# A change to a kernel

A Trainium2 kernel in raw Bass. Each change is traced through the code before it is run; then its result is given, and at the end why.

## The inputs

From the reference program:

~~~python
D_MODEL = 1024
BATCH = 1
SEQ = 256
DEPTH = 2
HEAD_DIM = 64
MIX_WIDTH = D_MODEL
DIFF_WIDTH = MIX_WIDTH // 2
DIFF_HEADS = DIFF_WIDTH // (2 * HEAD_DIM)
SWA_WIDTH = MIX_WIDTH - DIFF_WIDTH
SWA_Q_HEADS = SWA_WIDTH // HEAD_DIM
SWA_KV_HEADS = 2
SWA_GROUP = SWA_Q_HEADS // SWA_KV_HEADS
WINDOW = 128
BLOCK = 128
D_FF = ((8 * D_MODEL // 3 + 127) // 128) * 128
ROPE_THETA = 10000.0
ALPHA = (2.0 * DEPTH) ** 0.25
BETA = (8.0 * DEPTH) ** -0.25
LN_EPS = 1e-5
RMS_EPS = 1e-5
DQ = DIFF_HEADS * 2 * HEAD_DIM
DK = DIFF_HEADS * 2 * HEAD_DIM
DV = DIFF_HEADS * 2 * HEAD_DIM
SQ = SWA_Q_HEADS * HEAD_DIM
SK = SWA_KV_HEADS * HEAD_DIM
SV = SWA_KV_HEADS * HEAD_DIM
IN_COLS = DQ + DK + DV + SQ + SK + SV
CHUNK = 64
D_A = D_MODEL // 2
S5_H = 16
S5_G = D_A // S5_H
S5_P = 64
DT_MIN = 1e-3
DT_MAX = 1e-1
D_B = D_MODEL - D_A
POOL_WINDOWS = (2, 4, 8, 16)
POOL_GROUPS = len(POOL_WINDOWS)
POOL_C = D_B // POOL_GROUPS
SB_HEADS = 16
SB_HEAD_DIM = D_MODEL // SB_HEADS
TOP_K = 2
def setup_inputs(seed=0):
    out = dict(first_inputs(seed))
    for name, value in second_inputs(seed + 1).items():
        if name != "x":
            out[name + "_2"] = value
    return out
def setup_inputs(seed=0):
    import zlib
    import numpy as np
    out = dict(_drawn_inputs(seed))
    spreads = {}
    factors = {'swa_sink': 8.0,
     's5_lambda_re_2': 8.0,
     's5_b_im_2': 2.894,
     's5_c_re_2': 2.69,
     's5_c_im_2': 3.368,
     'ln_ffn_g_2': 3.963}
    for name, (base, spread) in spreads.items():
        noise = np.random.default_rng([zlib.crc32(name.encode()), seed]).standard_normal(out[name].shape)
        drawn = base * np.exp(spread * noise) if base else spread * noise
        out[name] = jnp.asarray(drawn.astype(out[name].dtype))
    for name, factor in factors.items():
        out[name] = (out[name] * factor).astype(out[name].dtype)
    return out
~~~

## The kernel

This version passes the check below. Parts that the changes do not touch are left out, as marked.

~~~python
import math
from contextlib import ExitStack, contextmanager
import numpy as np
import concourse.bass as bass
from concourse import mybir
ALU = mybir.AluOpType
ACT = mybir.ActivationFunctionType
F32 = mybir.dt.float32
F32R = mybir.dt.float32r
I32 = mybir.dt.int32
AX_X = mybir.AxisListType.X
P = 128
T = 256
TT = T // P
D = 1024
KD = D // P
DEPTH = 2
# ... lines 18 to 25 left out
HD = 64
SCALE = HD ** -0.5
# ... lines 28 to 30 left out
WINDOW = 128
# ... lines 32 to 44 left out
PAIRS = N_EXPERTS // 2
PAIR_ROUNDS = (PAIRS - 4) // 2
BEFORE_MOE = [2 * DEPTH * FF_UNITS + DEPTH * HYBRID_UNITS + S5_UNITS + PLE_UNITS]
BEFORE_MOE.append(BEFORE_MOE[0] + STICK_UNITS + PLE_UNITS)
N_UNITS = BEFORE_MOE[-1]
STREAM_AT = 16512
PLE = 256
G5, P5, H5 = 32, 64, 16
S5_TILES = G5 * P5 // P
CHUNK = 4
N_CHUNKS = T // CHUNK
POOL_COLS = P + 32
POOL_WINDOWS = (2, 4, 8, 16)
SLOTS = 64
ELSEWHERE = 4096.0
TWO_PI = 2.0 * math.pi
PI_IN = 3.1415925
ROUND = 1.5 * 2.0 ** 23
TP_HI = 6.28125
TP_MID = float(np.float32(TWO_PI - TP_HI) * 1.0)
TP_MID = math.floor((TWO_PI - TP_HI) * 2.0 ** 21) / 2.0 ** 21
TP_LO = TWO_PI - TP_HI - TP_MID
# ... lines 67 to 72 stand in the diff
C_FREQ, C_TIME, C_PAR, C_END = 0, 32, 288, 290
class Tally:
    def __init__(self, engine):
        self.engine, self.n, self.term = engine, {}, {}
    def __call__(self, sem, k=1):
        self.n[id(sem)] = self.n.get(id(sem), 0) + k
        return self.n[id(sem)] + self.term.get(id(sem), 0)
    def ahead(self, sem, k):
        return self.n.get(id(sem), 0) + k + self.term.get(id(sem), 0)
    @contextmanager
    def loop(self, rounds, per_round):
        start = {id(s): self.n.get(id(s), 0) for s, _ in per_round}
        before = dict(self.n)
        with self.engine.Fori(0, rounds) as i:
            self.term = {id(s): i * k for s, k in per_round}
            yield i
        for s, k in per_round:
            assert self.n.get(id(s), 0) - start[id(s)] == k, (s, k, self.n.get(id(s), 0) - start[id(s)])
            self.n[id(s)] = start[id(s)] + rounds * k
        for key, n in self.n.items():
            assert key in start or n == before.get(key), "a semaphore waited for, but not named"
        self.term = {}
def program(nc, a, out):
    with ExitStack() as ctx:
        def sb(name, shape, dt=F32):
            return ctx.enter_context(nc.sbuf_tensor(name, shape, dt))
        def bank(name):
            return ctx.enter_context(nc.psum_tensor(name, [P, 512], F32))
        def sem(name):
            return ctx.enter_context(nc.semaphore(name))
        raw = [sb(f"raw{i}", [P, UNIT]) for i in range(RAW)]
        hi = [sb(f"w_hi{i}", [P, UNIT], F32R) for i in range(RAW)]
        x = sb("x_rows", [P, TT, D])
        xt_hi = sb("xt_hi", [P, KD, T], F32R)
        xt_lo = sb("xt_lo", [P, KD, T], F32R)
        gate_h = sb("gate_h", [P, 2, TT, HALF])
        gate_act, h = gate_h[:, 0], gate_h[:, 1]
# ... lines 110 to 116 stand in the diff
        minus_half = sb("minus_half", [P, 4])
        cst = sb("cst", [P, C_END])
        masks = sb("masks", [P, 2 * TT * HD + TT * T])
        rope = masks[:, 0:2 * TT * HD].rearrange("p (a t d) -> p a t d", a=2, t=TT)
        swa_mask = masks[:, 2 * TT * HD:2 * TT * HD + TT * T].rearrange("p (t c) -> p t c", t=TT)
        causal = sb("causal", [P, P + 1])
        gates = sb("gates", [P, TT, N_EXPERTS])
        small = sb("small", [P, 384])
        params = sb("params", [P, 1064])
        pool_w = sb("pool_w", [P, 4, P])
        rw_hi = sb("rw_hi", [P, KD, N_EXPERTS], F32R)
        rw_lo = sb("rw_lo", [P, KD, N_EXPERTS], F32R)
        before = sb("before", [P, N_EXPERTS, N_EXPERTS])
        half_pi = sb("half_pi", [P, 1])
        position = sb("position", [P, TT], I32)
        work = nc.alloc_sbuf_tensor_at("work", [P, 14336], F32, offset=WORK_AT)
        slot_mem = nc.alloc_sbuf_tensor_at("slot_mem", [P, 13600], F32R, offset=WORK_AT)
        lo = [nc.alloc_sbuf_tensor_at(f"w_lo{i}", [P, UNIT], F32R, offset=STREAM_AT + 4 * UNIT * i) for i in range(RAW)]
        late = [nc.alloc_sbuf_tensor_at(f"late{i}", [P, UNIT], F32, offset=STREAM_AT + 4 * UNIT * (RAW + i))
                for i in range(RAW)]
# ... lines 137 to 142 stand in the diff
        h_bank = [h_pair[0][:, t, :] for t in range(TT)]
        score = [h_pair[0], y_pair[1]]
        turn_pair = ctx.enter_context(nc.psum_tensor("turn", [P, TT, 512], F32))
        turn_bank = [turn_pair[:, t, :] for t in range(TT)]
        unit_loaded = [sem(f"unit_loaded{i}") for i in range(RAW)]
        hi_ready = sem("hi_ready")
        lo_ready = sem("lo_ready")
# ... lines 150 to 155 stand in the diff
        y_half = sem("y_half")
        gate_ready = sem("gate_ready")
        h_ready = sem("h_ready")
        h_turned = sem("h_turned")
        ht_hi_ready = sem("ht_hi_ready")
        ht_lo_ready = sem("ht_lo_ready")
        var_ready = sem("var_ready")
        rstd_ready = sem("rstd_ready")
        x_ready = sem("x_ready")
        x_turned = sem("x_turned")
        xt_hi_ready = sem("xt_hi_ready")
        xt_lo_ready = sem("xt_lo_ready")
        tile_taken = sem("tile_taken")
        dve_link = sem("dve_link")
        act_link = sem("act_link")
        pool_link = sem("pool_link")
        angles = sem("angles")
        sines = sem("sines")
        x_final = sem("x_final")
        stored = sem("stored")
        lam_sums = sem("lam_sums")
        lam_exps = sem("lam_exps")
# ... lines 178 to 259 left out
        spare = nc.alloc_sbuf_tensor_at("spare", [P, 2 * UNIT], F32, offset=SPARE_AT)
        xt_wide = nc.alloc_sbuf_tensor_at("xt_wide", [P, 2 * UNIT], F32, offset=STREAM_AT + 4 * (2 * RAW * UNIT + TT * D))
        ring = []
        for l, q in enumerate(BEFORE_MOE):
            ring.append([])
            for r in range(MOE_RING):
# ... lines 266 to 268 left out
                ring[l].append(nc.alloc_sbuf_tensor_at(f"wide{l}_{r}", [P, 2 * UNIT], F32, offset=STREAM_AT + 4 * UNIT * a0)
# ... lines 270 to 356 left out
        after = carve(work, 8192 + 8 * ROW, 2, ROW)
# ... lines 358 to 364 left out
        b_nat = masks[:, 2 * TT * HD:2 * TT * HD + 512].rearrange("p (r i h) -> p r i h", r=2, i=S5_TILES)
# ... lines 366 to 377 left out
        lam_in = carve(params, 0, DEPTH, 4, HD)
# ... lines 379 to 411 left out
        tri_ones = swa_mask[:, 0, :]
# ... lines 413 to 420 left out
        turned = carve(work, 6144, 4, 2 * SLOTS)
        ye_hi = carve(slot_mem, 6656, 2, 512)
        ye_lo = carve(slot_mem, 7680, 2, 512)
        spread = carve(slot_mem, 12800, 2, T)
        gate_of = carve(small, 100, 2, 1)
        xt_all = carve(work, 2048, KD, T)
        silu_all = carve(work, 4096, TT, D_EXPERT)
        he_all = carve(work, 5120, TT, D_EXPERT)
        turned_all = carve(work, 6144, 4, T)
        def peeled_splits(j):
            if j <= FF_PEELED:
                return 3 * j + 2 + j // 2, 3 * j + 3 + j // 2, 3 * j + 4 + j // 2 + 2 * (j == FF_PEELED)
            return 3 * j + 5, 3 * j + 6, 3 * j + 7
        @block.gpsimd
        def _(pool):
            seen = Tally(pool)
            def link(ins):
                ins.then_inc(pool_link, 1)
                pool.wait_ge(pool_link, seen(pool_link))
            def load(dst, src, to=const_loaded):
                pool.dma_start(dst, src, allow_slow_non_contiguous=True).then_inc(to, 16)
# ... lines 442 to 450 stand in the diff
            load(position[:, :], a["positions"])
            load(params[:, 0:984], a["packed"])
            load_ln(a["ln_g"][0, 0], a["ln_b"][0, 0])
            pool.memset(minus_half[:, :], -0.5).then_inc(const_made, 1)
            pool.memset(half_pi[:, :], math.pi / 2).then_inc(const_made, 1)
            pool.memset(swa_mask[:, :, :], 0.0).then_inc(pool_link, 1)
            pool.memset(causal[:, 0:P], 0.0).then_inc(pool_link, 1)
            pool.memset(causal[:, P:P + 1], -FAR).then_inc(pool_link, 1)
            pool.memset(before[:, :, :], 1.0).then_inc(pool_link, 1)
            pool.wait_ge(pool_link, seen(pool_link, 4))
            pool.affine_select(out=swa_mask[:, 0, :], in_=swa_mask[:, 0, :], compare_op=ALU.is_ge, fill=FAR,
                               base=WINDOW, pattern=[[-1, T]], channel_multiplier=1).then_inc(const_made, 1)
            pool.affine_select(out=swa_mask[:, 1, :], in_=swa_mask[:, 1, :], compare_op=ALU.is_ge, fill=FAR,
                               base=WINDOW - P, pattern=[[1, T]], channel_multiplier=-1).then_inc(const_made, 1)
            pool.affine_select(out=causal[:, 0:P], in_=causal[:, 0:P], compare_op=ALU.is_gt, fill=FAR, base=0,
                               pattern=[[-1, P]], channel_multiplier=1).then_inc(const_made, 1)
            pool.affine_select(out=before[:, :, :], in_=before[:, :, :], compare_op=ALU.is_gt, fill=0.0, base=0,
                               pattern=[[1, N_EXPERTS], [-1, N_EXPERTS]], channel_multiplier=0).then_inc(const_made, 1)
            def split_low(first, last):
                for n in range(first, last):
                    pool.wait_ge(hi_ready, n + 1)
# ... lines 472 to 474 left out
            def ln_rstd():
                pool.wait_ge(const_made, 7)
                for t in range(TT):
                    pool.wait_ge(var_ready, seen(var_ready))
                    pool.tensor_tensor(rstd[:, t], moments[:, t, 1:2], minus_half[:, 0:1], ALU.pow).then_inc(rstd_ready, 1)
# ... lines 480 to 482 left out
            for l in range(DEPTH):
# ... lines 484 to 489 left out
                pool.tensor_tensor(srs, srs, minus_half[:, 0:1].broadcast_to([P, TT, DIFF_HEADS]), ALU.pow)\
# ... lines 491 to 510 left out
            link(pool.affine_select(out=tri_ones[:, 0:P], in_=tri_ones[:, 0:P], compare_op=ALU.is_ge, fill=0.0,
                                    base=0, pattern=[[1, P]], channel_multiplier=-1))
            pool.affine_select(out=tri_ones[:, 0:P], in_=tri_ones[:, 0:P], compare_op=ALU.not_equal,
                               fill=-ELSEWHERE, base=0, pattern=[[-1, P]], channel_multiplier=1)\
                .then_inc(const_made, 1)
# ... lines 516 to 534 left out
        def _(pe):
# ... lines 536 to 551 left out
            def turn_block(t, b, bank_, src):
                for k in range(4):
                    mm = pe.transpose(turn_bank[bank_][:, k * P:(k + 1) * P],
                                      src[:, t, (4 * b + k) * P:(4 * b + k + 1) * P], ident[:, :])
# ... lines 556 to 563 left out
            def turn_pair(r, get):
                if r >= 2:
                    pe.wait_ge(col_ready, seen(col_ready))
                for m in range(2):
                    for t in range(TT):
                        mm = pe.transpose(turn_bank[r % 2][:, m * T + t * P:m * T + (t + 1) * P], get(2 * r + m, t),
                                          ident[:, :])
# ... lines 571 to 615 left out
            def turn_h(p=False):
# ... lines 617 to 620 left out
                for k in range(2):
                    for t in range(TT):
                        mm = pe.transpose(turn_bank[0][:, k * T + t * P:k * T + (t + 1) * P], h[:, t, k * P:(k + 1) * P],
                                          ident[:, :])
                mm.then_inc(h_turned, 1)
            def turn_half(t, bank_):
                pe.wait_ge(h_ready, seen(h_ready))
                for k in range(2):
                    mm = pe.transpose(bank_[:, k * P:(k + 1) * P], h[:, t, k * P:(k + 1) * P], ident[:, :])
# ... lines 630 to 645 left out
            def s5_weights(j, at):
# ... lines 647 to 661 left out
                else:
# ... lines 663 to 667 left out
                    for q in range(4):
                        mm = pe.transpose(turn_bank[1][:, q * P:(q + 1) * P],
                                          b_w[:, ri, q].rearrange("p k f -> p (k f)"), ident[:, :])
                    mm.then_inc(win_turned, 1)
            def gated(ready, beside=None):
                peeled = FF_PEELED if beside is None else FF_STEPS - 2
                def step(j):
                    if beside is not None:
                        beside(j, 0)
                    tile(h_bank, half=first_half)
# ... lines 678 to 683 left out
                first_tile(h_bank, half=first_half, second=lambda: turn_x(1, ready=ready))
# ... lines 685 to 696 left out
                for u in range(2):
                    gate_up.append(unit(4))
                    mm = four(h_bank[0][:, :], gate_up[u], u, 0)
# ... lines 700 to 710 left out
                for u in range(2):
                    four(h_bank[1][:, :], gate_up[u], u, 1).then_inc(unit_used, 1)
                half_down(before, 1, 1, False, False).then_inc(unit_used, 1)
                turn_half(1, h_bank[0])
                turn_x(0)
                pe.wait_ge(ht_lo_ready, seen(ht_lo_ready))
                half_down(final, 1, 0, False, True).then_inc(y_half, 1)
                half_down(final, 1, 1, False, True).then_inc(unit_used, 1)
            def hybrid(l):
                def scores(i):
                    t = i % 2
                    k_tile = i // 2 if i < 8 else 4 + (i - 8) // 4
                    if i >= 2:
                        pe.wait_ge(exp_ready, 16 * l + i - 1)
                    if i == 1:
                        pe.wait_ge(tile_taken, seen(tile_taken, TT))
                    if i == 8:
                        pe.wait_ge(col_ready, seen(col_ready, 2))
                    for c in range(2):
                        rows = slice(HD * c, HD * c + HD)
                        mm = pe.matmul(score[t][:, c, 0:T], qt1[rows, i // 2, t * P:(t + 1) * P], kt1[rows, k_tile, :],
# ... lines 732 to 739 stand in the diff
                        pe.wait_ge(col_ready, seen.ahead(col_ready, 2))
                    if i < 8:
                        pe.wait_ge(prob_ready, 8 * l + i + 1)
                    else:
                        pe.wait_ge(exp_ready, 16 * l + i + 1)
                    for c in range(1 if i < 8 else 2):
                        src = p1[:, i % 2] if i < 8 else e1[:, i % 2, c]
                        for kt_ in range(2):
                            mm = pe.transpose(turn_bank[i % 2][:, c * T + kt_ * P:c * T + (kt_ + 1) * P],
                                              src[:, kt_ * P:(kt_ + 1) * P], ident[:, :])
                    mm.then_inc(prob_turned, 1)
                def pv(i):
                    t = i % 2
                    if i == 0:
                        pe.wait_ge(tile_taken, seen(tile_taken, TT))
                    if i < 8:
                        pe.wait_ge(pt_ready, seen(pt_ready))
                    else:
                        pe.wait_ge(swa_pt, 8 * l + i - 7)
                    if i in (8, 9):
                        pe.wait_ge(diff_read, TT * l + t + 1)
                    for c in range(1 if i < 8 else 2):
                        if i < 8:
                            cols = slice((i // 2) * P, (i // 2 + 1) * P)
                            dst = y_bank[t][0][:, cols]
                        else:
                            head = 2 * ((i - 8) // 2) + c
                            dst = y_bank[t][0][:, head * HD:(head + 1) * HD]
                            kv = head // (SWA_Q // 2)
                            cols = slice(512 + kv * HD, 512 + (kv + 1) * HD)
# ... lines 770 to 800 left out
                pe.wait_ge(mix_ready, seen(mix_ready))
                turn_block(0, 0, 0, mix)
                pv(15)
                pe.wait_ge(mix_ready, seen(mix_ready))
                turn_block(1, 0, 1, mix)
                pe.wait_ge(xt_lo_ready, seen(xt_lo_ready))
                part(0, 0)
                pe.wait_ge(swa_out, seen(swa_out))
                turn_block(0, 1, 0, mix)
                part(0, 1)
                pe.wait_ge(xt_lo_ready, seen(xt_lo_ready))
                pe.wait_ge(swa_out, seen(swa_out))
                turn_block(1, 1, 1, mix)
                pe.wait_ge(xt_lo_ready, seen(xt_lo_ready))
                part(0, 2)
                part(0, 3)
                pe.wait_ge(xt_lo_ready, seen(xt_lo_ready))
                second_tile(part)
            def stick_breaking():
                banks = [y_bank[t][c] for t in range(TT) for c in range(2)]
                def scores(p):
                    if p >= 1:
# ... lines 823 to 832 stand in the diff
                                           kt2[rows, p, k * P:(k + 1) * P], start=k < t, stop=True)
                    mm.then_inc(scores_ready, 1)
                def turn(p):
                    pe.wait_ge(w_ready, p + 1)
                    for c in range(2):
                        for n, at in enumerate((0, P + 1, 2 * P + 1)):
                            mm = pe.transpose(turn_bank[c][:, n * P:(n + 1) * P], taken[:, p % 2, c, at:at + P], ident[:, :])
                    mm.then_inc(prob_turned, 1)
                def pv(p):
                    if p == 0:
                        pe.wait_ge(tile_taken, seen(tile_taken, 2 * TT))
                    pe.wait_ge(pt_ready, seen(pt_ready))
                    for k in range(2):
                        for c in range(2):
                            head = 2 * p + c
                            at = (p % 2) * T + k * P
                            mm = pe.matmul(banks[p // 2][HD * c:HD * c + HD, at:(p % 2 + 1) * T],
                                           v2[:, k, head * HD:(head + 1) * HD], wt2[:, p % 2, c, 2 * k * P:(k + 2) * P],
                                           start=k == 0, stop=k == 1)
                    mm.then_inc(pv_done, 1)
                for j in range(6):
                    if j == 5:
# ... lines 855 to 882 left out
            def s5_and_pool():
# ... lines 884 to 896 left out
                def states(c):
# ... lines 898 to 902 left out
                    for q in range(4):
                        for ri in range(2):
                            at = (4 * ri + q) * N_CHUNKS
                            mm = pe.matmul(h_bank[c % 2][:, at:at + N_CHUNKS], w_in[:, c, ri, q, :], u_s[:, c, q, :],
                                           start=True, stop=True)
                    mm.then_inc(bu_ready, 1)
                def window_means():
                    pe.wait_ge(row_ready, seen(row_ready, TT))
                    pe.wait_ge(pool_loaded, 16 * 2)
                    for g in range(4):
                        bank_, base = y_bank[g // 2][0], (g % 2) * T
                        rows = [v[:, g * P:(g + 1) * P] for v in ab_row]
                        mm = pe.matmul(bank_[:, base:base + P + 16], rows[0], pool_mat[:, g, 16:POOL_COLS], start=g % 2 == 0,
# ... lines 916 to 918 left out
                        pe.matmul(bank_[:, base + P:base + P + 16], rows[1], pool_mat[:, g, 0:16], start=False, stop=False)
                        mm = pe.matmul(bank_[:, base + P + 16:base + T], rows[1], pool_mat[:, g, 32:P + 16], start=False,
# ... lines 921 to 944 left out
                def gate(w, first, last):
                    for k in range(first, last):
                        pe.wait_ge(xt_lo_ready, seen(xt_lo_ready))
                        for m in range(4):
                            mm = mm3(pe, h_bank[m // 2][:, (m % 2) * T:(m % 2 + 1) * T],
# ... lines 950 to 997 left out
            def before_experts(l):
                def route(t):
                    pe.wait_ge(xt_lo_ready, seen(xt_lo_ready, 2))
                    for k in range(KD):
                        mm = mm3(pe, h_bank[t][:, 0:N_EXPERTS], xt_part(k, t), (rw_hi[:, k, :], rw_lo[:, k, :]),
# ... lines 1003 to 1022 left out
                for at, left, t, start, stop in products:
                    mm = pe.matmul(h_bank[0][:, at * N_EXPERTS:(at + 1) * N_EXPERTS], left, chosen[:, t], start=start,
# ... lines 1025 to 1033 left out
                gather(l, 0, 1, h_bank[1])
# ... lines 1035 to 1053 left out
            def gathered_experts(l):
                gate_bank, up_bank, xe_bank, side_bank = h_bank[0], h_bank[1], turn_bank[0], turn_bank[1]
                def half(b):
                    return slice(SLOTS * b, SLOTS * b + SLOTS)
# ... lines 1058 to 1069 left out
                def turn_weighted(p):
                    pe.wait_ge(weighted_ready[l], seen(weighted_ready[l]))
                    for t in range(TT):
                        mm = pe.transpose(side_bank[:, t * P:(t + 1) * P], weighted[:, p, t, :], ident[:, :])
                        mm.then_inc((moe_used, weighted_turned)[t][l], 1)
                def turn_pair_of(release):
                    pe.wait_ge(he_ready[l], seen(he_ready[l]))
                    for k in range(4):
                        mm = pe.transpose(gate_bank[:, k * P:(k + 1) * P], he[:, k * P:(k + 1) * P], ident[:, :])
# ... lines 1079 to 1134 left out
                pe.transpose(turn_bank[0][:, 0:P], ident[:, :], ident[:, :]).then_inc(moe_used[l], 1)
            def whole_experts(l):
                banks = [(h_bank[0], turn_bank[1]), (h_bank[1], turn_bank[0])]
                def weights(e, s, begun):
                    return (moe_half if e % 2 else moe_pair)(l, s, not begun)[e % 2]
                def expert(e, begun=True, last=False):
# ... lines 1141 to 1154 left out
                    for t in range(TT):
                        for k in range(4):
                            mm = pe.transpose(h_bank[k // 2][:, k % 2 * T + t * P:k % 2 * T + (t + 1) * P],
                                              he_all[:, t, k * P:(k + 1) * P], ident[:, :])
# ... lines 1159 to 1166 left out
                        for c in range(2):
                            for k in range(4):
                                mm = pe.matmul(y_bank[t][c][:, :], turned_all[:, k, t * P:(t + 1) * P],
                                               w[c][:, k, :], start=first and k == 0, stop=last and k == 3)
                                if odd and t == 1 and c == 1 and k == 0:
                                    mm.then_inc(moe_used[l], 1)
                            if t == 0 and last:
                                mm.then_inc(y_half, 1)
                    mm.then_inc(down_done[l], 1)
                for t in range(TT):
                    for k in range(KD):
                        mm = pe.transpose((h_bank + turn_bank)[k // 2][:, k % 2 * T + t * P:k % 2 * T + (t + 1) * P],
                                          x[:, t, k * P:(k + 1) * P], ident[:, :])
                mm.then_inc(x_turned_again[l], 1)
                pe.wait_ge(xt_again[l], 1)
                for e in range(2):
                    expert(e, begun=False)
                with seen.loop(N_EXPERTS // 2 - 2, [(s, 32) for s in moe_loaded] + [(he_ready[l], 2), (turned_ready[l], 2)]):
                    for e in range(2):
                        expert(e)
                for e in range(2):
                    expert(e, last=e == 1)
# ... lines 1189 to 1195 stand in the diff
                gated(None if l == 0 else x_ready)
                hybrid(l)
                gated(x_ready, beside=s5_weights if l == DEPTH - 1 else None)
            for l in range(DEPTH):
                (s5_and_pool, stick_breaking)[l]()
                before_experts(l)
                experts(l)
                if l < DEPTH - 1:
                    turn_x(0)
        @block.scalar
        def _(act):
            seen = Tally(act)
            n = [0]
            def link(ins):
                ins.then_inc(act_link, 1)
                act.wait_ge(act_link, seen(act_link))
            base = [0]
            def split(times=1):
                for _ in range(times):
                    r = n[0] % RAW
                    act.wait_ge(unit_loaded[r], seen(unit_loaded[r], 32))
                    act.activation(hi[r][:, :], raw[r][:, :], ACT.Copy).then_inc(hi_ready, 1)
                    n[0] += 1
            def split_to(k):
                split(base[0] + k - n[0])
            def stage_done(units):
                seen(unit_used, base[0] + units - seen.n.get(id(unit_used), 0))
                base[0] += units
            def wait_units(k):
                act.wait_ge(unit_used, base[0] + k)
            def gated(aside=(), beside=None):
                def silu(t):
                    act.activation(gate_act[:, t], h_bank[t][:, 0:HALF], ACT.Silu).then_inc(gate_ready, 1)
# ... lines 1229 to 1283 left out
                high_half(1, h_bank[0])
# ... lines 1285 to 1300 left out
            def make_lambda():
                act.wait_ge(const_loaded, 16 * N_LOADS)
                act.wait_ge(const_made, 7)
                act.wait_ge(lam_sums, 1)
                act.activation(lam_e, lam_e, ACT.Exp).then_inc(lam_exps, 1)
            def make_rope():
                act.wait_ge(angles, seen(angles))
                act.activation(rope[:, 1], rope[:, 0], ACT.Sin).then_inc(act_link, 1)
                link(act.activation(rot[:, 0, 0:TT * HD].rearrange("p (t d) -> p t d", t=TT), rope[:, 0], ACT.Abs))
                act.wait_ge(act_link, seen(act_link))
                act.activation(rope[:, 0], rot[:, 0, 0:TT * HD].rearrange("p (t d) -> p t d", t=TT), ACT.Sin,
                               bias=half_pi[:, 0:1], scale=-1.0).then_inc(sines, 1)
            def hybrid(l):
# ... lines 1314 to 1322 left out
                def exps(i):
# ... lines 1324 to 1329 left out
                    for c in range(2):
                        head = i // 2 if i < 8 else 2 * ((i - 8) // 2) + c
                        neg, total = (neg_diff[:, b, c], diff_sum[:, b, c]) if i < 8 else (neg_swa[:, b], swa_sum[:, b])
                        ins = act.activation(e1[:, b, c], score[b][:, c, 0:T], ACT.Exp, bias=neg[:, head:head + 1],
# ... lines 1334 to 1352 left out
            def stick_breaking():
                base = 16 * DEPTH
                seen(scores_ready, base)
                seen(prob_turned, base)
                high_xt(1)
                def sigmoids(p):
# ... lines 1359 to 1362 left out
                    act.activation(left[:, b], score[0][:, :, 0:ROW], ACT.Sigmoid, scale=-SCALE).then_inc(left_ready, 1)
                    if p >= 2:
                        act.wait_ge(prob_turned, base + p - 1)
                    act.activation(taken[:, b], score[0][:, :, 0:ROW], ACT.Sigmoid, scale=SCALE).then_inc(taken_ready, 1)
# ... lines 1367 to 1369 left out
                def high_bank(b):
                    act.wait_ge(pv_done, base + 2 * b + 2)
# ... lines 1372 to 1410 left out
            def s5_outputs():
                act.wait_ge(zeros_made, 2)
                act.wait_ge(s5_loaded, 16 * 2)
                for g in range(2):
                    r = slice(P5 * g, P5 * g + P5)
# ... lines 1416 to 1418 left out
            def s5_weights(j, at):
# ... lines 1420 to 1422 left out
                if at == 1:
                    act.wait_ge(k_done, c + 1)
                    for q in range(4):
                        r = slice(32 * q, 32 * q + 32)
# ... lines 1427 to 1434 left out
            def s5_and_pool():
# ... lines 1436 to 1487 left out
                for b in range(2):
                    act.wait_ge(glu_done, b + 1)
                    act.activation(g5[:, 2 * b:2 * b + 2, :], h_bank[b][:, :].rearrange("p (m t) -> p m t", m=2),
# ... lines 1491 to 1501 left out
            def before_experts(l):
                def scores(t):
                    act.wait_ge(routed, seen(routed))
                    act.activation(r_s[:, t], h_bank[t][:, 0:N_EXPERTS], ACT.Sigmoid).then_inc(route_sig, 1)
# ... lines 1506 to 1520 left out
                copy_xe(l, 0, 1, h_bank[1])
# ... lines 1522 to 1541 left out
            def gathered_experts(l):
                def pair(p, next_=True):
                    act.wait_ge(gate_done[l], seen(gate_done[l]))
                    act.activation(silu, h_bank[0][:, :], ACT.Silu).then_inc(silu_ready[l], 1)
# ... lines 1546 to 1548 left out
                    act.activation(turned.rearrange("p k s -> p (k s)"), h_bank[0][:, :], ACT.Copy).then_inc(turned_ready[l], 1)
# ... lines 1550 to 1553 left out
                    for c, src in enumerate((h_bank[1], turn_bank[1])):
# ... lines 1555 to 1563 left out
            def whole_experts(l):
                act.wait_ge(x_turned_again[l], 1)
                for g, src in enumerate(h_bank + turn_bank):
                    ins = act.activation(xt_all[:, 2 * g:2 * g + 2, :], src[:, :].rearrange("p (k t) -> p k t", k=2), ACT.Copy)
                ins.then_inc(xt_again[l], 1)
                with seen.loop(N_EXPERTS, [(gate_done[l], 1), (he_turned[l], 1)]):
                    act.wait_ge(gate_done[l], seen(gate_done[l]))
                    for t, src in enumerate((h_bank[0], turn_bank[1])):
# ... lines 1572 to 1574 left out
                    for g in range(2):
                        ins = act.activation(turned_all[:, 2 * g:2 * g + 2, :],
                                             h_bank[g][:, :].rearrange("p (k t) -> p k t", k=2), ACT.Copy)
# ... lines 1578 to 1601 left out
        def _(dve):
# ... lines 1603 to 1607 left out
            base = [0]
# ... lines 1609 to 1615 left out
            def split_to(k):
                split(base[0] + k - n[0])
# ... lines 1618 to 1621 left out
            def wait_units(k):
                dve.wait_ge(unit_used, base[0] + k)
# ... lines 1624 to 1628 left out
            def low_half(t, bank_):
                dve.wait_ge(ht_hi_ready, seen(ht_hi_ready))
                at = (slice(None), slice(None), slice(t * P, (t + 1) * P))
                dve.tensor_tensor(ht_lo[at], bank_[:, 0:2 * P].rearrange("p (k c) -> p k c", k=2), ht_hi[at].bitcast(F32),
                                  ALU.subtract).then_inc(ht_lo_ready, 1)
            def gated(k, aside=(), looped=True):
                def product(t):
                    dve.wait_ge(gate_ready, seen(gate_ready))
                    dve.tensor_tensor(h[:, t], h_bank[t][:, HALF:2 * HALF], gate_act[:, t], ALU.mult).then_inc(h_ready, 1)
# ... lines 1638 to 1670 left out
                low_half(1, h_bank[0])
# ... lines 1672 to 1674 left out
                base[0] += FF_UNITS
            def matrix_norm(k, units, cols=(0, 1)):
# ... lines 1677 to 1679 left out
                base[0] += units
# ... lines 1681 to 1700 left out
            def low_block(t, b, bank_):
                dve.wait_ge(xt_hi_ready, seen(xt_hi_ready))
                at = (slice(None), slice(4 * b, 4 * b + 4), slice(t * P, (t + 1) * P))
                dve.tensor_tensor(xt_lo[at], turn_bank[bank_][:, :].rearrange("p (k t) -> p k t", k=4),
                                  xt_hi[at].bitcast(F32), ALU.subtract).then_inc(xt_lo_ready, 1)
            def low_xt(t):
                for b in range(2):
                    low_block(t, b, b)
            def reduce_angle(dst, src, whole):
                link(dve.tensor_scalar(whole, src, 1.0 / TWO_PI, ROUND, ALU.mult, ALU.add))
                link(dve.tensor_scalar(whole, whole, ROUND, None, ALU.subtract))
                for part, first in ((TP_HI, src), (TP_MID, dst), (TP_LO, dst)):
                    link(dve.scalar_tensor_tensor(out=dst, in0=whole, scalar=-part, in1=first, op0=ALU.mult, op1=ALU.add))
                return dve.tensor_scalar(dst, dst, PI_IN, -PI_IN, ALU.min, ALU.max)
            def make_lambda():
                dve.wait_ge(const_loaded, 16 * N_LOADS)
                prod = rot[:, 0, 0:DEPTH * 2 * HD].rearrange("p (l i d) -> p l i d", l=DEPTH, i=2)
                for l in range(DEPTH):
                    v = lam_in[:, l].rearrange("p (i j) d -> p j i d", j=2)
                    link(dve.tensor_tensor(prod[:, l], v[:, 0], v[:, 1], ALU.mult))
                dve.tensor_reduce(lam_e, prod, AX_X, ALU.add).then_inc(lam_sums, 1)
                dve.wait_ge(lam_exps, 1)
                for l in range(DEPTH):
                    link(dve.tensor_tensor(minus_lam[:, l:l + 1], lam_e[:, l, 1:2], lam_e[:, l, 0:1], ALU.subtract))
                    link(dve.tensor_scalar(minus_lam[:, l:l + 1], minus_lam[:, l:l + 1], lambda_init(l), None, ALU.subtract))
# ... lines 1726 to 1731 stand in the diff
                whole = rot[:, 1, 64:64 + TT * 32].rearrange("p (t f) -> p t f", t=TT)
                red = rot[:, 1, 128:128 + TT * 32].rearrange("p (t f) -> p t f", t=TT)
                for t in range(TT):
                    link(dve.tensor_scalar(ang[:, t], freq, pos[:, t:t + 1], None, ALU.mult))
                link(reduce_angle(red, ang, whole))
                link(dve.tensor_copy(rope[:, 0, :, 0:32], red))
                dve.tensor_copy(rope[:, 0, :, 32:64], red).then_inc(angles, 1)
                dve.wait_ge(sines, 1)
                link(dve.tensor_scalar(rope[:, 1, :, 0:32], rope[:, 1, :, 0:32], -1.0, None, ALU.mult))
            def rotate(l, j, t, src, heads, dsts):
                cos = rope[:, 0, t:t + 1, :].broadcast_to([P, heads, HD])
                sin = rope[:, 1, t:t + 1, :].broadcast_to([P, heads, HD])
                by_cos = rot[:, t, 0:heads * HD].rearrange("p (h d) -> p h d", h=heads)
                by_sin = h_bank[t][:, 0:heads * HD].rearrange("p (h d) -> p h d", h=heads)
                if j >= 1:
                    dve.wait_ge(row_ready, 4 * TT * l + TT * (j - 1) + t + 1)
                dve.tensor_tensor(by_sin[:, :, 0:32], src[:, :, 32:64], sin[:, :, 0:32], ALU.mult).then_inc(dve_link, 1)
                dve.tensor_tensor(by_sin[:, :, 32:64], src[:, :, 0:32], sin[:, :, 32:64], ALU.mult).then_inc(dve_link, 1)
                dve.tensor_tensor(by_cos, src, cos, ALU.mult).then_inc(tile_taken, 1)
                dve.wait_ge(dve_link, seen(dve_link, 2))
                dve.wait_ge(tile_taken, seen(tile_taken))
# ... lines 1753 to 1755 left out
            def hybrid(l):
# ... lines 1757 to 1775 left out
                def maxima(i):
                    b = i % 2
                    dve.wait_ge(scores_ready, seen(scores_ready))
                    s = score[b][:, :, 0:T]
                    if i < 8:
                        dve.tensor_reduce(neg_diff[:, b, :, i // 2], s, AX_X, ALU.max, negate=True).then_inc(neg_ready, 1)
                    else:
                        two = slice(2 * ((i - 8) // 2), 2 * ((i - 8) // 2) + 2)
                        link(dve.tensor_reduce(nmax[:, b], s, AX_X, ALU.max, negate=True))
                        dve.tensor_tensor(neg_swa[:, b, two], nmax[:, b], neg_sink[:, l, two], ALU.min)                            .then_inc(neg_ready, 1)
                def combine(i):
                    b, h = i % 2, slice(i // 2, i // 2 + 1)
# ... lines 1788 to 1842 left out
                for t in range(TT):
                    dve.wait_ge(pv_done, 16 * l + 15 + t)
                    dve.tensor_tensor(mix[:, t, 512:D].rearrange("p (h d) -> p h d", h=SWA_Q),
                                      y_bank[t][0][:, :].rearrange("p (h d) -> p h d", h=SWA_Q),
                                      each(swa_sum[:, t], SWA_Q, HD), ALU.mult).then_inc(swa_out, 1)
# ... lines 1848 to 1917 left out
            def s5_powers():
# ... lines 1919 to 1928 left out
                times(lam_pow_re[:, 1:2], lam_pow_im[:, 1:2], slice(0, 1), lam_pow_re[:, 0:1], lam_pow_im[:, 0:1], 1)
                times(lam_pow_re[:, 2:4], lam_pow_im[:, 2:4], slice(0, 2), lam_pow_re[:, 1:2], lam_pow_im[:, 1:2], 2)
                times(in_re[:, 1:4], in_im[:, 1:4], slice(0, 3), in_re[:, 0:1], in_im[:, 0:1], 3)
# ... lines 1932 to 1942 left out
            def out_weights(k):
# ... lines 1944 to 1951 left out
                for g in range(2):
                    r, cols = slice(P5 * g, P5 * g + P5), slice(H5 * g, H5 * g + H5)
# ... lines 1954 to 1962 left out
            def in_weights(c):
                if c > 0:
                    dve.wait_ge(win_turned, 2 * c)
                tiles = slice(4 * c, 4 * c + 4)
# ... lines 1967 to 1972 left out
                for g in range(2):
                    r, cols = slice(P5 * g, P5 * g + P5), slice(H5 * g, H5 * g + H5)
# ... lines 1975 to 1985 left out
            def s5_and_pool():
# ... lines 1987 to 2016 left out
                def scan(c, between=((), (), (), ())):
# ... lines 2018 to 2025 left out
                    bu = h_bank[c % 2][:, :].rearrange("p (r n) -> p r n", r=2)
# ... lines 2027 to 2072 left out
                for b in range(2):
                    two = slice(2 * b, 2 * b + 2)
# ... lines 2075 to 2085 left out
            def before_experts(l):
                low_xt(1)
                split_to(4)
                if l == 0:
                    dve.wait_ge(const_made, 8)
# ... lines 2091 to 2105 left out
                score = r_two[:, 7].rearrange("p (t g) -> p t g", t=TT)
# ... lines 2107 to 2116 left out
                for t in range(TT):
                    rank(score[:, t], t, N_GROUPS, r_grp[:, t])
# ... lines 2119 to 2136 left out
                dve.tensor_scalar(slot_of, h_bank[0][:, 0:TT * N_EXPERTS].rearrange("p (t e) -> p t e", t=TT), ELSEWHERE,
                                  None, ALU.add).then_inc(dve_link, 1)
                link(dve.tensor_reduce(most, h_bank[0][:, TT * N_EXPERTS:(TT + 1) * N_EXPERTS], AX_X, ALU.max))
# ... lines 2140 to 2144 left out
                for t in range(TT):
# ... lines 2146 to 2149 left out
                    for c in range(2):
                        at = slice(c * 512, (c + 1) * 512)
# ... lines 2152 to 2156 left out
                base[0] += PLE_UNITS
# ... lines 2158 to 2192 left out
            def gathered_experts(l):
                def pair(e, p, next_=True):
# ... lines 2195 to 2206 left out
                    dve.scalar_tensor_tensor(out=he, in0=h_bank[1][:, :], scalar=gate_of[:, p], in1=silu, op0=ALU.mult,
                                             op1=ALU.mult).then_inc(he_ready[l], 1)
                    if not next_ and l < DEPTH - 1:
                        split()
                    for c, src in enumerate((h_bank[1], turn_bank[1])):
                        dve.wait_ge(ye_high[l], seen(ye_high[l]))
                        dve.tensor_tensor(ye_lo[:, c, :], src[:, :], ye_hi[:, c, :].bitcast(F32), ALU.subtract)\
                            .then_inc(ye_ready[l], 1)
                for p in range(2):
                    pair(2 * p, p)
                with seen.loop(PAIR_ROUNDS, [(weighted_turned[l], 2), (spread_ready[l], 2), (silu_ready[l], 2),
                                             (up_done[l], 2), (ye_high[l], 4)]) as i:
                    for p in range(2):
                        pair(4 * i + (4 + 2 * p), p)
                pair(N_EXPERTS - 4, 0)
                pair(N_EXPERTS - 2, 1, next_=False)
            def whole_experts(l):
                dve.wait_ge(x_turned_again[l], 1)
                mix_input()
                with seen.loop(N_EXPERTS, [(silu_ready[l], 1), (up_done[l], 1)]) as e:
                    dve.wait_ge(silu_ready[l], seen(silu_ready[l]))
                    dve.wait_ge(up_done[l], seen(up_done[l]))
                    for t, up in enumerate((h_bank[1], turn_bank[0])):
# ... lines 2230 to 2235 stand in the diff
                gated(3 * l, aside=(make_lambda, make_angles) if l == 0 else ())
                hybrid(l)
                if l < DEPTH - 1:
                    gated(3 * l + 2, aside=(s5_parameters, s5_powers))
                else:
                    gated(3 * l + 2, aside=s5_asides(), looped=False)
            for l in range(DEPTH):
                (s5_and_pool, stick_breaking)[l]()
                before_experts(l)
                experts(l)
def lambda_init(l):
    return 0.8 - 0.6 * math.exp(-0.3 * l)
def constants():
    c = np.zeros((P, C_END), np.float32)
    c[:, C_FREQ:C_FREQ + 32] = np.power(np.float32(10000.0), -np.arange(0, HD, 2, dtype=np.float32) / np.float32(HD))
    c[:, C_TIME:C_TIME + T] = np.arange(T)
    for g in range(2):
        c[:, C_PAR + g] = (np.arange(P) // H5) % 2 == g
    return c
def window_matrices():
    token, time = np.arange(T)[:, None], np.arange(T)[None, :]
# ... lines 2257 to 2347 left out
~~~

## The check

Each version is built for the chip and then run in the instruction-level simulator with its race detector on. The run must end, and the outputs must be finite and agree with the reference within bounds. A version can fail by a data race, a semaphore race, a deadlock, NaN or inf, wrong values, a read of memory that it has not written, or a refusal by the build. The simulator fills memory that was never written with NaN and refuses most reads of bytes that still belong to an earlier tile.

## Change 1, to the kernel above

~~~diff
--- before.py
+++ after.py
@@ -67,6 +67,9 @@
 GELU_C = 2.0 * math.sqrt(2.0 / math.pi)
 ROW = 3 * P + 2
 WORK_AT = 171968
+IDENT_AT = 155776
+MASKS_AT = 157664
+CAUSAL_AT = 160736
 SPARE_AT = WORK_AT + 4 * 8704
 XT_LO_AT = STREAM_AT + 4 * (2 * RAW * UNIT + TT * D + KD * T)
 HT_AT = XT_LO_AT + 4 * (KD * T + 2 * TT * HALF)
@@ -110,7 +113,7 @@
         ht_hi = sb("ht_hi", [P, 2, T], F32R)
         ht_lo = sb("ht_lo", [P, 2, T], F32R)
         ln_gb = sb("ln_gb", [P, 2, D])
-        ident = sb("ident", [P, P])
+        ident_first = sb("ident", [P, P])
         stats = sb("stats", [P, TT, 2, 6])
         moments = sb("moments", [P, TT, 2])
         rstd = sb("rstd", [P, TT, 1])
@@ -137,6 +140,11 @@
         pooled_t = nc.alloc_sbuf_tensor_at("pooled_t", [P, 4, T], F32, offset=XT_LO_AT)
         pool_rows = nc.alloc_sbuf_tensor_at("pool_rows", [P, TT, 512], F32, offset=HT_AT)
         overflow = sb("overflow", [P, 1], I32)
+        late_far = sb("late_far", [P, P + 2], F32R)
+        ident_r = nc.alloc_sbuf_tensor_at("ident_r", [P, P], F32R, offset=IDENT_AT)
+        ident = ident_r[:, :].bitcast(F32)
+        swa_far = nc.alloc_sbuf_tensor_at("swa_far", [P, TT, T], F32R, offset=MASKS_AT + 8 * TT * HD)
+        causal_far = nc.alloc_sbuf_tensor_at("causal_far", [P, P + 2], F32R, offset=CAUSAL_AT)
         y_pair, h_pair = ([ctx.enter_context(nc.psum_tensor(name, [P, TT, 512], F32)) for name in names]
                           for names in (("y0", "y1"), ("hh",)))
         y_bank = [[y_pair[c][:, t, :] for c in range(2)] for t in range(TT)]
@@ -150,6 +158,8 @@
         unit_used = sem("unit_used")
         const_loaded = sem("const_loaded")
         const_made = sem("const_made")
+        ident_made = sem("ident_made")
+        masks_ready = sem("masks_ready")
         gb_loaded = sem("gb_loaded")
         x_loaded = [sem(f"x_loaded{t}") for t in range(TT)]
         first_half = sem("first_half")
@@ -442,9 +452,9 @@
             def load_ln(g, b):
                 load(ln_gb[:, 0, :], g.partition_broadcast(P), gb_loaded)
                 load(ln_gb[:, 1, :], b.partition_broadcast(P), gb_loaded)
-            pool.memset(ident[:, :], 0.0).then_inc(pool_link, 1)
+            pool.memset(ident_first[:, :], 0.0).then_inc(pool_link, 1)
             pool.wait_ge(pool_link, seen(pool_link))
-            pool.affine_select(out=ident[:, :], in_=ident[:, :], compare_op=ALU.not_equal, fill=1.0, base=0,
+            pool.affine_select(out=ident_first[:, :], in_=ident_first[:, :], compare_op=ALU.not_equal, fill=1.0, base=0,
                                pattern=[[-1, P]], channel_multiplier=1).then_inc(const_made, 1)
             pool.wait_ge(unit_loaded[2], 32)
             load(cst[:, :], a["constants"])
@@ -732,8 +742,9 @@
                                        start=True, stop=i < 8)
                     if i >= 8:
                         other = slice((1 - t) * P, (2 - t) * P)
+                        pe.wait_ge(masks_ready, 6)
                         for c in range(2):
-                            mm = pe.matmul(score[t][:, c, other], ident[:, :], swa_mask[:, t, other], start=False, stop=True)
+                            mm = pe.matmul(score[t][:, c, other], ident_r[:, :], swa_far[:, t, other], start=False, stop=True)
                     mm.then_inc(scores_ready, 1)
                 def turn(i):
                     if i == 0:
@@ -823,10 +834,14 @@
                         pe.wait_ge(taken_ready, p)
                     if p == 1:
                         pe.wait_ge(col_ready, seen(col_ready, 2))
-                    for at, t, k in ((0, 0, 0), (P + 1, 1, 0), (2 * P + 1, 1, 1)):
+                    for at, t, k in ((0, 0, 0), (2 * P + 1, 1, 1), (P + 1, 1, 0)):
                         if k == t:
                             for c in range(2):
-                                pe.matmul(h_bank[c][:, at:at + P + 1], ident[:, :], causal[:, :], start=True, stop=False)
+                                if t == 0:
+                                    pe.matmul(h_bank[c][:, 0:P + 2], ident_r[:, :], causal_far[:, :], start=True, stop=False)
+                                else:
+                                    pe.matmul(h_bank[c][:, at - 1:at + P + 1], ident_r[:, :], late_far[:, :], start=True,
+                                              stop=False)
                         for c in range(2):
                             rows = slice(HD * c, HD * c + HD)
                             mm = pe.matmul(h_bank[c][:, at:at + P], qt2[rows, p, t * P:(t + 1) * P],
@@ -1189,7 +1204,7 @@
                 pe.wait_ge(down_done[l], N_EXPERTS)
                 pe.transpose(turn_bank[0][:, 0:P], ident[:, :], ident[:, :]).then_inc(moe_used[l], 1)
                 pe.transpose(turn_bank[0][:, 0:P], ident[:, :], ident[:, :]).then_inc(moe_out, 1)
-            pe.wait_ge(const_made, 1)
+            pe.wait_ge(ident_made, 1)
             pe.wait_ge(x_loaded[0], 16)
             turn_x(0, ready=None)
             for l in range(DEPTH):
@@ -1726,6 +1741,14 @@
                     link(dve.tensor_scalar(sub_g[:, l], sub_g[:, l], 1.0 - lambda_init(l), None, ALU.mult))
                 link(dve.tensor_scalar(neg_sink, sink, -1.0, None, ALU.mult))
             def make_angles():
+                dve.wait_ge(const_made, 7)
+                dve.tensor_copy(late_far[:, 0:1], minus_half[:, 0:1]).then_inc(masks_ready, 1)
+                dve.tensor_copy(late_far[:, 1:P + 2], causal[:, :]).then_inc(masks_ready, 1)
+                dve.tensor_copy(causal_far[:, P + 1:P + 2], minus_half[:, 0:1]).then_inc(masks_ready, 1)
+                dve.tensor_copy(causal_far[:, 0:P + 1], causal[:, :]).then_inc(masks_ready, 1)
+                for t in range(TT):
+                    other = slice((1 - t) * P, (2 - t) * P)
+                    dve.tensor_copy(swa_far[:, t, other], swa_mask[:, t, other]).then_inc(masks_ready, 1)
                 pos = small[:, 52:54]
                 link(dve.tensor_copy(pos, position[:, :]))
                 ang = rot[:, 1, 0:TT * 32].rearrange("p (t f) -> p t f", t=TT)
@@ -2230,6 +2253,8 @@
                         ins = dve.scalar_tensor_tensor(out=he_all[:, t], in0=up[:, :], scalar=column(gates, t, e),
                                                        in1=silu_all[:, t], op0=ALU.mult, op1=ALU.mult)
                     ins.then_inc(he_ready[l], 1)
+            dve.wait_ge(const_made, 1)
+            dve.tensor_copy(ident_r[:, :], ident_first[:, :]).then_inc(ident_made, 1)
             low_xt(0)
             split_to(2)
             for l in range(DEPTH):
~~~

### Trace

1. Hunks in order.
 - Constants `IDENT_AT`, `MASKS_AT` and `CAUSAL_AT` are added.
 - The `ident` allocation is renamed `ident_first`.
 - New SBUF `late_far` [P,130] F32R, plus tensors `ident_r`, `swa_far`, `causal_far` at fixed offsets. `ident` becomes a bitcast of `ident_r`.
 - Semaphores `ident_made` and `masks_ready` are added.
 - Pool builds `ident_first`.
 - PE hybrid scores: the mask matmul uses F32R operands behind `masks_ready` 6.
 - PE stick scores: block order changes, masks are 130 columns wide, banks `h_bank[0..1]`.
 - The PE start waits for `ident_made`.
 - DVE `make_angles` makes six mask copies; the DVE start makes one identity copy.

2. Do the fixed offsets hit the intended tensors? From `ident`, rounding each allocation up to 32 bytes: ident 512, stats 96, moments 32, rstd 32, minus_half 32, cst 1160 to 1184. The sum is 1888, and 155776 + 1888 = 157664 = `MASKS_AT`. Masks take 768*4 = 3072, giving 160736 = `CAUSAL_AT`. The base itself, from `STREAM_AT` 16512, leaves 139264 bytes. With `HALF` = 256, x, xt_hi, xt_lo, gate_h, ht_hi, ht_lo and ln_gb take 40960, so raw plus hi take 98304, or `RAW*UNIT` = 12288. `RAW` and `UNIT` stand in left-out lines, but the round number fits. `swa_far` starts 8*2*64 = 1024 bytes in, exactly after rope's 256 floats. The three offsets agree with one another.

3. Does `causal_far` overrun? `causal` is 129 floats, 516 bytes, padded to 544; `causal_far` needs 520. Its last column lies in padding, so no neighbour is overwritten.

4. Does `late_far` fit below `WORK_AT` = 171968? `N_EXPERTS` is left out; the loop `4*i+(4+2*p)` followed by `N_EXPERTS-4` suits 16. From 160736: causal 544 gives 161280; gates 128, small 1536, params 4256, pool_w 2048, rw_hi and rw_lo 1024, before 1024, half_pi 32, position 32 give 171360; overflow 32 gives 171392; late_far 544 gives 171936. That is 32 bytes short of `work`. `work` itself ends at 171968 + 57344 = 229312, under 229376. Further `sb` calls in the left-out lines cannot be excluded, though the printed ones fill the space neatly.

5. Who orders the identity? Pool's memset is waited for through `pool_link`, then `affine_select` gives `const_made` its first increment. DVE does `dve.wait_ge(const_made, 1)` and copies in place, incrementing `ident_made`; PE waits for 1 before `turn_x(0)`. The next `const_made` increment, from the minus_half memset, sits behind `pool.wait_ge(unit_loaded[2], 32)` and the same Pool queue; the Trainium skill calls that queue strict FIFO per Q7 core, and completion needs all eight cores. The memset cannot complete on all cores before the select has. No cycle forms: Pool needs nothing from DVE here, and DVE reaches `low_xt(0)` only afterwards. Zeros and ones survive F32R rounding.

6. Is every source of the six copies ready? `const_made` counts ident 1, minus_half 2, half_pi 3, swa halves 4 and 5, causal 6, before 7. `dve.wait_ge(const_made, 7)` covers them all, and the -FAR column is covered by Pool's four-count `pool_link` wait before the selects. Pool reaches 7 after merely issuing loads, so this wait cannot block DVE forever. The eighth increment belongs to `tri_ones` much later, and a ge-wait is unaffected by it.

7. Do the copies race one another? `late_far[:,1:130]` reads `causal`, then `causal_far[:,0:129]` rewrites those bytes with no wait between. That is a write after a read on one engine. The page warns of same-engine read-after-write; here no later copy reads an earlier copy's output. VectorE is strict FIFO and the next op starts after the pipe empties, so the reader has taken its input first. The two `late_far` writes are disjoint (column 0; 1 to 129), as are the two `causal_far` writes. Each in-place copy maps an element onto itself with equal size, so a split into two ports does not shift data. This remains the place a strict detector would look at first.

8. Is `masks_ready` 6 the full count? Two for late_far, two for causal_far, two for swa_far: six, all from `make_angles`, called once for l = 0. PE waits for 6 at each i from 8 to 15; in layer 1 it is already met. DVE runs `make_angles` in `gated(0)`, ahead of its own hybrid, so no cycle arises. Stick breaking has no wait of its own, but PE passed this one earlier in its queue.

9. Are the swa columns read the ones written? t=0 reads 128..255, t=1 reads 0..127, and the DVE loop uses the same `other`. Pool's later `tri_ones[:,0:P]` touches t=0 columns 0..127, outside them. `b_nat` reuses the whole area; its ordering is in left-out lines and is not altered. The mask matmul keeps `start=False`, accumulating on bits set by the preceding score matmul across T columns.

10. Stick banks by hand, c = 0. Block (0,0): mask start over 0..129, scores add at 0..127. Column 128 holds -FAR, column 129 holds -0.5. Block (2P+1,1,1), at = 257: mask start over 256..386 exclusive, so late_far[0] lands at 256, late_far[1..128] at 257..384, and -FAR at 385. `start` clears the bank's bits but not data, and block 0 needs no more accumulation. Scores then add at 257..384, whose bits are set. Block (P+1,1,0): k < t, so start is True over 129..256, overwriting both -0.5 columns. The final row is 0..385, equal to `ROW` = 386. In the old order, a 130-column mask last would have spoiled 256; the swap prevents that.

11. Does the swap leave a wrong signal or overwrite? `scores_ready` now rides on the c=1 matmul of (1,0), issued last; matmuls complete in order. Columns 0..385 of pair p-1 are protected by `pe.wait_ge(taken_ready, p)`, and the extra columns stay inside that range. The same holds for p=7.

12. Are the operands legal? Both mask operands are F32R, written as F32R by DVE; SBUF inputs, fp32 PSUM output, at most 130 columns in one bank. Offsets 0 and 256 and width 130 are even. Transposes still see F32 through the bitcast. FAR's value is left out; rounding a mask constant changes little, since it only has to be large. Zero mask entries are exact.

13. Weighing: no printed line yields a stale read, a missed count or a spoiled column. The riskiest new access is the 130-column mask spilling into 129 and 256, closed by the start=True matmul of block (1,0) issued last. The remaining doubts are the 32-byte margin under `WORK_AT` and the unwaited write-after-read in step 7. The forecast is a pass.

Verdict before the run: it passes the check (chance of passing: 80 in 100).

### Result

The version passed the check.

## Why change 1 passed

A near version read memory that it had not written, or went out of bounds:

~~~text
RuntimeError: Attempt to read data for sbuf tensor ident (id: 25) accessed memory that's potentially conflicting with
  - ident_r_65 (line 144, 
~~~

From that version to this one:

~~~diff
--- before.py
+++ after.py
@@ -114,5 +114,5 @@
         ht_lo = sb("ht_lo", [P, 2, T], F32R)
         ln_gb = sb("ln_gb", [P, 2, D])
-        ident = sb("ident", [P, P])
+        ident_first = sb("ident", [P, P])
         stats = sb("stats", [P, TT, 2, 6])
         moments = sb("moments", [P, TT, 2])
@@ -143,4 +143,5 @@
         late_far = sb("late_far", [P, P + 2], F32R)
         ident_r = nc.alloc_sbuf_tensor_at("ident_r", [P, P], F32R, offset=IDENT_AT)
+        ident = ident_r[:, :].bitcast(F32)
         swa_far = nc.alloc_sbuf_tensor_at("swa_far", [P, TT, T], F32R, offset=MASKS_AT + 8 * TT * HD)
         causal_far = nc.alloc_sbuf_tensor_at("causal_far", [P, P + 2], F32R, offset=CAUSAL_AT)
@@ -452,7 +453,7 @@
                 load(ln_gb[:, 0, :], g.partition_broadcast(P), gb_loaded)
                 load(ln_gb[:, 1, :], b.partition_broadcast(P), gb_loaded)
-            pool.memset(ident[:, :], 0.0).then_inc(pool_link, 1)
+            pool.memset(ident_first[:, :], 0.0).then_inc(pool_link, 1)
             pool.wait_ge(pool_link, seen(pool_link))
-            pool.affine_select(out=ident[:, :], in_=ident[:, :], compare_op=ALU.not_equal, fill=1.0, base=0,
+            pool.affine_select(out=ident_first[:, :], in_=ident_first[:, :], compare_op=ALU.not_equal, fill=1.0, base=0,
                                pattern=[[-1, P]], channel_multiplier=1).then_inc(const_made, 1)
             pool.wait_ge(unit_loaded[2], 32)
@@ -2254,5 +2255,5 @@
                     ins.then_inc(he_ready[l], 1)
             dve.wait_ge(const_made, 1)
-            dve.tensor_copy(ident_r[:, :], ident[:, :]).then_inc(ident_made, 1)
+            dve.tensor_copy(ident_r[:, :], ident_first[:, :]).then_inc(ident_made, 1)
             low_xt(0)
             split_to(2)
~~~

The easiest place to break is the aliasing of old tensors by new ones. `ident_r` lies on the bytes of the tensor allocated as `"ident"`, and DVE writes it with `dve.tensor_copy(ident_r[:, :], ident_first[:, :])`. From then on those bytes belong to `ident_r`. The message shows the rule: a read through `ident` is refused because it is "potentially conflicting with" `ident_r_65`.

In the near version, `ident` was still the first tensor. The copy's destination was `ident_r`, so every later `pe.transpose(..., ident[:, :])` read under the stale name. The message does not name the reader; a PE transpose is likely. The passing version defines `ident = ident_r[:, :].bitcast(F32)`, so those reads use the new owner. `ident_first` is left with Pool's build and the one read by the copy that transfers ownership.

The masks keep the same discipline in the printed lines. `late_far[:, 1:P + 2]` reads `causal` before `causal_far` overwrites it. PE then reads only `swa_far`, `causal_far` and `late_far`. Pool's later `tri_ones[:,0:P]` lies in the half of `swa_mask[:, 0, :]` that the `t = 0` copy does not write.

In the stick banks, the 130-column mask at 256 is followed by the `start=True` block at `P + 1`, which restores columns 129 and 256.

On a chip. No chip run of this version is shown, and a pass in the simulator leaves that open.

The trace in hindsight. The forecast was right. Steps 10 and 11 close the PSUM risk, and steps 5, 6 and 8 the ordering. No step asks which tensor name owns the overlaid bytes; step 12 notes only that transposes "see F32 through the bitcast", missing that the bitcast also prevents the refusal.

Step 6: "after merely issuing loads" is false; Pool also waits for `unit_loaded[2]` at 32 and for `pool_link`.

Step 7: "the next op starts after the pipe empties" is false as a general rule; the Trainium skill's VectorE page says an op that is not held starts earlier.

The pass settles, for the simulator only, the 32-byte margin and the unwaited write after read. Steps 2, 4, 9 and 12 rested partly on left-out lines (`RAW`, `UNIT`, `N_EXPERTS`, `b_nat`'s ordering, `FAR`).

To carry over. When a change lays a second tensor over an existing one and writes through it, check that every later read of those bytes goes through the new tensor or a view of it, and that the old name is read only up to the copy that hands the bytes over, or after the bytes read have been written again through the old name.
